# Instruction emission for the raw-engine two-block kernel: recorded per-engine queues replaced by one walk of the program per engine

A Trainium2 kernel in raw Bass, reviewed for correctness before it was run.

## The reference

~~~python
import jax, jax.numpy as jnp
from jax import lax
import numpy as np
import math
D_MODEL = 1024
BATCH = 1
SEQ = 256
DEPTH = 1
CONV_CH = D_MODEL
CONV_WIDTH = 31
N_HEADS = 16
HEAD_DIM = 64
ATTN_DIM = N_HEADS * HEAD_DIM
DILATION_GROUPS = ((128, 1), (512, 4), (2048, 16))
ATTN_BLOCK = 128
D_FF = 2816
FFN_CONV_WIDTH = 3
EPS = 1e-6
SPLITS = (2 * CONV_CH, 2 * CONV_CH + ATTN_DIM, 2 * CONV_CH + 2 * ATTN_DIM, 2 * CONV_CH + 3 * ATTN_DIM)
IN_COLS = 2 * CONV_CH + 3 * ATTN_DIM + 2 * D_MODEL
def rms_norm(x, g):
    xf = x.astype(jnp.float32)
    xf = xf * lax.rsqrt(jnp.mean(xf * xf, axis=-1, keepdims=True) + EPS)
    return (xf * g.astype(jnp.float32)).astype(x.dtype)
def causal_depthwise_conv(u, w, b):
    width, ch = w.shape
    out = lax.conv_general_dilated(
        u, w[:, None, :].astype(u.dtype), window_strides=(1,), padding=[(width - 1, 0)],
        dimension_numbers=('NWC', 'WIO', 'NWC'), feature_group_count=ch)
    return out + b.astype(u.dtype)
def alibi_slopes(n_heads):
    return 2.0 ** (-8.0 * jnp.arange(1, n_heads + 1, dtype=jnp.float32) / n_heads)
def dilated_window_attention(q, k, v, slopes, window, dilation):
    B, S, H, Dh = q.shape
    n_back = window // dilation
    L = S // dilation
    nb = -(-L // ATTN_BLOCK)
    Lp = nb * ATTN_BLOCK
    def to_sub(t):
        t = t.reshape(B, L, dilation, H, Dh).transpose(0, 2, 1, 3, 4).reshape(B * dilation, L, H, Dh)
        t = jnp.pad(t, ((0, 0), (0, Lp - L), (0, 0), (0, 0)))
        return t.reshape(B * dilation, nb, ATTN_BLOCK, H, Dh)
    def with_prev(t):
        prev = jnp.pad(t, ((0, 0), (1, 0), (0, 0), (0, 0), (0, 0)))[:, :-1]
        return jnp.concatenate([prev, t], axis=2)
    qb = to_sub(q)
    kc = with_prev(to_sub(k))
    vc = with_prev(to_sub(v))
    scores = jnp.einsum('nbqhd,nbkhd->nbhqk', qb, kc)
    steps = (jnp.arange(ATTN_BLOCK)[:, None] + ATTN_BLOCK) - jnp.arange(2 * ATTN_BLOCK)[None, :]
    valid = (steps >= 0) & (steps <= n_back)
    first_block = (jnp.arange(nb) == 0)[:, None, None]
    prev_cols = (jnp.arange(2 * ATTN_BLOCK) < ATTN_BLOCK)[None, None, :]
    valid = valid[None] & ~(first_block & prev_cols)
    dist = (steps * dilation).astype(jnp.float32)
    scores = scores - slopes[:, None, None] * dist
    scores = jnp.where(valid[None, :, None], scores, -jnp.inf)
    m = jnp.max(scores, axis=-1, keepdims=True)
    p = jnp.exp(scores - m)
    den = jnp.sum(p, axis=-1)
    o = jnp.einsum('nbhqk,nbkhd->nbqhd', p, vc) / jnp.swapaxes(den, 2, 3)[..., None]
    lse = jnp.swapaxes(m[..., 0] + jnp.log(den), 2, 3)
    def from_sub(t):
        rest = t.shape[3:]
        t = t.reshape(B, dilation, Lp, *rest)[:, :, :L]
        return jnp.swapaxes(t, 1, 2).reshape(B, S, *rest)
    return from_sub(o), from_sub(lse)
def first_inputs(seed: int = 0) -> dict:
    key = jax.random.key(seed)
    ks = jax.random.split(key, 18)
    f32 = jnp.float32
    def nrm(k, shape, scale):
        return jax.random.normal(k, shape, f32) * scale
    return {
        'x': nrm(ks[0], (BATCH, SEQ, D_MODEL), 1.0),
        'norm1_g': 1.0 + nrm(ks[1], (DEPTH, D_MODEL), 0.1),
        'w_in': nrm(ks[2], (DEPTH, D_MODEL, IN_COLS), D_MODEL ** -0.5),
        'gate_b': nrm(ks[3], (DEPTH, 2 * D_MODEL), 0.02),
        'conv_w': nrm(ks[4], (DEPTH, CONV_WIDTH, CONV_CH), CONV_WIDTH ** -0.5),
        'conv_b': nrm(ks[5], (DEPTH, CONV_CH), 0.02),
        'conv_norm_g': 1.0 + nrm(ks[6], (DEPTH, CONV_CH), 0.1),
        'w_conv_out': nrm(ks[7], (DEPTH, CONV_CH, D_MODEL), CONV_CH ** -0.5),
        'q_norm_g': 1.0 + nrm(ks[8], (DEPTH, HEAD_DIM), 0.1),
        'k_norm_g': 1.0 + nrm(ks[9], (DEPTH, HEAD_DIM), 0.1),
        'w_attn_out': nrm(ks[10], (DEPTH, ATTN_DIM, D_MODEL), ATTN_DIM ** -0.5),
        'w_out': nrm(ks[11], (DEPTH, D_MODEL, D_MODEL), D_MODEL ** -0.5),
        'norm2_g': 1.0 + nrm(ks[12], (DEPTH, D_MODEL), 0.1),
        'w_up': nrm(ks[13], (DEPTH, D_MODEL, 2 * D_FF), D_MODEL ** -0.5),
        'ffn_conv_w': nrm(ks[14], (DEPTH, FFN_CONV_WIDTH, 2 * D_FF), FFN_CONV_WIDTH ** -0.5),
        'ffn_conv_b': nrm(ks[15], (DEPTH, 2 * D_FF), 0.02),
        'w_down': nrm(ks[16], (DEPTH, D_FF, D_MODEL), D_FF ** -0.5),
    }
def first_block(x, norm1_g, w_in, gate_b, conv_w, conv_b, conv_norm_g, w_conv_out,
              q_norm_g, k_norm_g, w_attn_out, w_out, norm2_g, w_up, ffn_conv_w,
              ffn_conv_b, w_down):
    B, S, _ = x.shape
    slopes = alibi_slopes(N_HEADS)
    for l in range(DEPTH):
        h = rms_norm(x, norm1_g[l])
        z = h @ w_in[l].astype(h.dtype)
        glu_in, q, k, v, gate_logits = jnp.split(z, SPLITS, axis=-1)
        a_val, a_gate = jnp.split(glu_in, 2, axis=-1)
        a = a_val * jax.nn.sigmoid(a_gate)
        a = causal_depthwise_conv(a, conv_w[l], conv_b[l])
        a = jax.nn.silu(rms_norm(a, conv_norm_g[l]))
        y_a = a @ w_conv_out[l].astype(a.dtype)
        q = rms_norm(q.reshape(B, S, N_HEADS, HEAD_DIM), q_norm_g[l]).astype(jnp.float32) * HEAD_DIM ** -0.5
        k = rms_norm(k.reshape(B, S, N_HEADS, HEAD_DIM), k_norm_g[l]).astype(jnp.float32)
        v = v.reshape(B, S, N_HEADS, HEAD_DIM).astype(jnp.float32)
        outs, lses = [], []
        for window, dilation in DILATION_GROUPS:
            o_g, lse_g = dilated_window_attention(q, k, v, slopes, window, dilation)
            outs.append(o_g)
            lses.append(lse_g)
        mix = jax.nn.softmax(jnp.stack(lses), axis=0)
        o = jnp.einsum('gbsh,gbshd->bshd', mix, jnp.stack(outs))
        o = o.astype(x.dtype).reshape(B, S, ATTN_DIM)
        y_b = o @ w_attn_out[l].astype(o.dtype)
        g = jax.nn.sigmoid(gate_logits + gate_b[l].astype(gate_logits.dtype))
        g_a, g_b = jnp.split(g, 2, axis=-1)
        x = x + (g_a * y_a + g_b * y_b) @ w_out[l].astype(x.dtype)
        h = rms_norm(x, norm2_g[l])
        u = causal_depthwise_conv(h @ w_up[l].astype(h.dtype), ffn_conv_w[l], ffn_conv_b[l])
        u_val, u_gate = jnp.split(u, 2, axis=-1)
        x = x + (jax.nn.silu(u_gate) * u_val) @ w_down[l].astype(x.dtype)
    return x
MLA_HEADS = 8
MLA_NOPE_DIM = 64
MLA_ROPE_DIM = 32
MLA_QK_DIM = MLA_NOPE_DIM + MLA_ROPE_DIM
MLA_V_DIM = 64
MLA_WIDTH = MLA_HEADS * MLA_V_DIM
MLA_Q_RANK = 384
MLA_KV_RANK = 256
ROPE_THETA = 10000.0
Q_BLOCK = 128
GLA_HEADS = 4
GLA_DV = D_MODEL // 2
GLA_DK = GLA_DV // 2
GLA_HEAD_K = GLA_DK // GLA_HEADS
GLA_HEAD_V = GLA_DV // GLA_HEADS
GLA_GATE_RANK = 16
GLA_GATE_TAU = 16.0
GLA_CHUNK = 64
D_FF_2 = -(-8 * D_MODEL // (3 * 256)) * 256
NORM_EPS = 1e-6
IN_SIZES = (MLA_Q_RANK, MLA_KV_RANK, MLA_ROPE_DIM,
            GLA_DK, GLA_DK, GLA_DV, GLA_GATE_RANK, GLA_DV,
            D_MODEL, D_MODEL)
D_IN = sum(IN_SIZES)
def rmsnorm(x, w):
    xf = x.astype(jnp.float32)
    y = xf * lax.rsqrt(jnp.mean(xf * xf, axis=-1, keepdims=True) + NORM_EPS)
    return (y * w.astype(jnp.float32)).astype(x.dtype)
def rope_tables(positions):
    half = MLA_ROPE_DIM // 2
    inv = 1.0 / (ROPE_THETA ** (jnp.arange(half, dtype=jnp.float32) / half))
    ang = positions.astype(jnp.float32)[..., None] * inv
    return jnp.cos(ang), jnp.sin(ang)
def apply_rope(x, cos, sin):
    x1, x2 = jnp.split(x.astype(jnp.float32), 2, axis=-1)
    return jnp.concatenate([x1 * cos - x2 * sin, x2 * cos + x1 * sin], axis=-1).astype(x.dtype)
def mla(c_q, c_kv, k_rope, cos, sin, norm_cq, w_uq, norm_ckv, w_ukv):
    B, S, _ = c_q.shape
    H = MLA_HEADS
    q = (rmsnorm(c_q, norm_cq) @ w_uq).reshape(B, S, H, MLA_QK_DIM)
    q_nope, q_rope = q[..., :MLA_NOPE_DIM], q[..., MLA_NOPE_DIM:]
    q_rope = apply_rope(q_rope, cos[:, :, None], sin[:, :, None])
    kv = (rmsnorm(c_kv, norm_ckv) @ w_ukv).reshape(B, S, H, MLA_NOPE_DIM + MLA_V_DIM)
    k_nope, v = kv[..., :MLA_NOPE_DIM], kv[..., MLA_NOPE_DIM:]
    k_rope = apply_rope(k_rope, cos, sin)
    k = jnp.concatenate([k_nope, jnp.broadcast_to(k_rope[:, :, None], (B, S, H, MLA_ROPE_DIM)).astype(k_nope.dtype)], axis=-1)
    q = jnp.concatenate([q_nope, q_rope], axis=-1) * (MLA_QK_DIM ** -0.5)
    nb = S // Q_BLOCK
    q_blocks = q.reshape(B, nb, Q_BLOCK, H, MLA_QK_DIM).transpose(1, 0, 2, 3, 4)
    key_idx = jnp.arange(S)
    def attend(args):
        q_blk, start = args
        s = jnp.einsum('bqhd,bkhd->bhqk', q_blk, k).astype(jnp.float32)
        q_idx = start + jnp.arange(Q_BLOCK)
        mask = key_idx[None, :] <= q_idx[:, None]
        s = jnp.where(mask, s, -jnp.inf)
        p = jax.nn.softmax(s, axis=-1).astype(v.dtype)
        return jnp.einsum('bhqk,bkhd->bqhd', p, v)
    o = lax.map(attend, (q_blocks, jnp.arange(nb) * Q_BLOCK))
    return o.transpose(1, 0, 2, 3, 4).reshape(B, S, MLA_WIDTH)
def gla(q, k, v, g_lr, og, w_gate2, b_gate, norm_o):
    B, S, _ = q.shape
    H, C = GLA_HEADS, GLA_CHUNK
    n = S // C
    log_a = jax.nn.log_sigmoid((g_lr @ w_gate2 + b_gate).astype(jnp.float32)) / GLA_GATE_TAU
    def heads(t, d):
        return t.reshape(B, S, H, d).transpose(0, 2, 1, 3).astype(jnp.float32)
    def chunks(t):
        return t.reshape(B, H, n, C, t.shape[-1]).transpose(2, 0, 1, 3, 4)
    qh = heads(q, GLA_HEAD_K) * (GLA_HEAD_K ** -0.5)
    kh = heads(k, GLA_HEAD_K)
    vh = heads(v, GLA_HEAD_V)
    gh = heads(log_a, GLA_HEAD_K)
    bcum = jnp.cumsum(chunks(gh), axis=3)
    causal = jnp.tril(jnp.ones((C, C), dtype=bool))
    def step(state, xs):
        qc, kc, vc, bc = xs
        o_inter = jnp.einsum('bhcd,bhde->bhce', qc * jnp.exp(bc), state)
        diff = bc[:, :, :, None, :] - bc[:, :, None, :, :]
        decay = jnp.exp(jnp.where(causal[:, :, None], diff, -jnp.inf))
        attn = jnp.einsum('bhid,bhjd,bhijd->bhij', qc, kc, decay)
        o_intra = jnp.einsum('bhij,bhje->bhie', attn, vc)
        b_last = bc[:, :, -1:, :]
        k_dec = kc * jnp.exp(b_last - bc)
        state = jnp.exp(b_last[:, :, 0, :])[..., None] * state + jnp.einsum('bhcd,bhce->bhde', k_dec, vc)
        return state, o_inter + o_intra
    state0 = jnp.zeros((B, H, GLA_HEAD_K, GLA_HEAD_V), jnp.float32)
    _, o = lax.scan(step, state0, (chunks(qh), chunks(kh), chunks(vh), bcum))
    o = o.transpose(1, 0, 3, 2, 4).reshape(B, S, H, GLA_HEAD_V)
    o = rmsnorm(o, norm_o).reshape(B, S, GLA_DV)
    o = o * jax.nn.silu(og.astype(jnp.float32))
    return o.astype(q.dtype)
def second_inputs(seed: int = 0) -> dict:
    key = jax.random.key(seed)
    ks = jax.random.split(key, 24)
    L, D = DEPTH, D_MODEL
    def w(k, shape, fan_in):
        return jax.random.normal(k, shape, jnp.float32) * (fan_in ** -0.5)
    def gain(k, shape):
        return 1.0 + 0.02 * jax.random.normal(k, shape, jnp.float32)
    return {
        "x": jax.random.normal(ks[0], (BATCH, SEQ, D), jnp.float32),
        "positions": jnp.broadcast_to(jnp.arange(SEQ, dtype=jnp.int32), (BATCH, SEQ)),
        "ln_mix": gain(ks[1], (L, D)),
        "w_in": w(ks[2], (L, D, D_IN), D),
        "mla_norm_cq": gain(ks[3], (L, MLA_Q_RANK)),
        "mla_w_uq": w(ks[4], (L, MLA_Q_RANK, MLA_HEADS * MLA_QK_DIM), MLA_Q_RANK),
        "mla_norm_ckv": gain(ks[5], (L, MLA_KV_RANK)),
        "mla_w_ukv": w(ks[6], (L, MLA_KV_RANK, MLA_HEADS * (MLA_NOPE_DIM + MLA_V_DIM)), MLA_KV_RANK),
        "mla_w_o": w(ks[7], (L, MLA_WIDTH, D), MLA_WIDTH),
        "gla_w_gate2": w(ks[8], (L, GLA_GATE_RANK, GLA_DK), GLA_GATE_RANK),
        "gla_b_gate": 0.1 * jax.random.normal(ks[9], (L, GLA_DK), jnp.float32),
        "gla_norm": gain(ks[10], (L, GLA_HEAD_V)),
        "gla_w_o": w(ks[11], (L, GLA_DV, D), GLA_DV),
        "w_out": w(ks[12], (L, D, D), D),
        "ln_ffn": gain(ks[13], (L, D)),
        "ffn_w_gate": w(ks[14], (L, D, D_FF_2), D),
        "ffn_w_up": w(ks[15], (L, D, D_FF_2), D),
        "ffn_w_down": w(ks[16], (L, D_FF_2, D), D_FF_2),
        "final_norm": gain(ks[17], (D,)),
    }
def second_block(x, positions, ln_mix, w_in, mla_norm_cq, mla_w_uq, mla_norm_ckv, mla_w_ukv, mla_w_o,
              gla_w_gate2, gla_b_gate, gla_norm, gla_w_o, w_out, ln_ffn, ffn_w_gate, ffn_w_up,
              ffn_w_down, final_norm):
    offsets = np.cumsum(IN_SIZES)[:-1].tolist()
    cos, sin = rope_tables(positions)
    h = x
    for l in range(DEPTH):
        u = rmsnorm(h, ln_mix[l])
        z = u @ w_in[l]
        c_q, c_kv, k_rope, g_q, g_k, g_v, g_lr, g_og, gate_a, gate_b = jnp.split(z, offsets, axis=-1)
        y_a = mla(c_q, c_kv, k_rope, cos, sin, mla_norm_cq[l], mla_w_uq[l], mla_norm_ckv[l], mla_w_ukv[l]) @ mla_w_o[l]
        y_b = gla(g_q, g_k, g_v, g_lr, g_og, gla_w_gate2[l], gla_b_gate[l], gla_norm[l]) @ gla_w_o[l]
        mix = jax.nn.sigmoid(gate_a) * y_a + jax.nn.sigmoid(gate_b) * y_b
        h = h + mix @ w_out[l]
        u = rmsnorm(h, ln_ffn[l])
        h = h + (jax.nn.silu(u @ ffn_w_gate[l]) * (u @ ffn_w_up[l])) @ ffn_w_down[l]
    return rmsnorm(h, final_norm)
def setup_inputs(seed=0):
    out = dict(first_inputs(seed))
    for name, value in second_inputs(seed + 1).items():
        if name != "x":
            out[name + "_2"] = value
    return out
def reference(
    x, norm1_g, w_in, gate_b, conv_w, conv_b, conv_norm_g, w_conv_out, q_norm_g, k_norm_g,
    w_attn_out, w_out, norm2_g, w_up, ffn_conv_w, ffn_conv_b, w_down, positions_2, ln_mix_2,
    w_in_2, mla_norm_cq_2, mla_w_uq_2, mla_norm_ckv_2, mla_w_ukv_2, mla_w_o_2, gla_w_gate2_2,
    gla_b_gate_2, gla_norm_2, gla_w_o_2, w_out_2, ln_ffn_2, ffn_w_gate_2, ffn_w_up_2,
    ffn_w_down_2, final_norm_2,
):
    x = first_block(
        x, norm1_g, w_in, gate_b, conv_w, conv_b, conv_norm_g, w_conv_out, q_norm_g, k_norm_g,
        w_attn_out, w_out, norm2_g, w_up, ffn_conv_w, ffn_conv_b, w_down,
    )
    return second_block(
        x, positions_2, ln_mix_2, w_in_2, mla_norm_cq_2, mla_w_uq_2, mla_norm_ckv_2,
        mla_w_ukv_2, mla_w_o_2, gla_w_gate2_2, gla_b_gate_2, gla_norm_2, gla_w_o_2, w_out_2,
        ln_ffn_2, ffn_w_gate_2, ffn_w_up_2, ffn_w_down_2, final_norm_2,
    )
_drawn_inputs = setup_inputs
def setup_inputs(seed=0):
    import zlib
    import numpy as np
    out = dict(_drawn_inputs(seed))
    spreads = {}
    factors = {'gate_b': 8.0,
     'conv_b': 2.963,
     'q_norm_g': 3.24,
     'k_norm_g': 2.852,
     'ffn_conv_b': 3.359,
     'ln_mix_2': 4.66,
     'mla_norm_cq_2': 8.0,
     'mla_norm_ckv_2': 8.0,
     'gla_b_gate_2': 5.179,
     'gla_norm_2': 8.0,
     'ln_ffn_2': 13.862,
     'final_norm_2': 8.072}
    for name, (base, spread) in spreads.items():
        noise = np.random.default_rng([zlib.crc32(name.encode()), seed]).standard_normal(out[name].shape)
        drawn = base * np.exp(spread * noise) if base else spread * noise
        out[name] = __import__('jax').numpy.asarray(drawn.astype(out[name].dtype))
    for name, factor in factors.items():
        out[name] = (out[name] * factor).astype(out[name].dtype)
    return out
~~~

## The kernel before

This version passed the check below.

Parts that the change does not touch are left out, as marked.

~~~python
import types
from contextlib import ExitStack
import numpy as np
import concourse.bass as bass
from concourse import mybir
F32 = mybir.dt.float32
F32R = mybir.dt.float32r
I32 = mybir.dt.int32
ALU = mybir.AluOpType
ACT = mybir.ActivationFunctionType
AX = mybir.AxisListType
P = 128
S = 256
D = 1024
KD = D // P
FT = 22
NH = 16
MH = 8
CB = 8
CW = CB * P
NRAW = 5
NSL = 5
AHEAD = 3
EPS = 1e-6
NEG = -1e30
TWO_PI = 2.0 * np.pi
C1 = 6.28125
C2 = float(np.float32(np.round((TWO_PI - C1) * 2 ** 19) / 2 ** 19))
C3 = float(np.float32(TWO_PI - C1 - C2))
PI_F = 3.1415925
MAGIC = 12582912.0
LEVELS = (0, 32, 16, 8, 4, 2, 1)
def rng(a, n=P):
    return list(range(a, a + n))
def stream_jobs():
    jobs = []
    def add(key, name, cols, kt):
        jobs.append((key, name, cols, kt))
    for i in range(KD):
        add(("ag", i), "w_in", rng(1024 + i * P), KD)
        add(("av", i), "w_in", rng(i * P), KD)
    for n in range(2):
        add(("v", n), "w_in", rng(4096 + n * 512, 512), KD)
    for i in range(KD):
        add(("q", i), "w_in", rng(2048 + i * P), KD)
        add(("k", i), "w_in", rng(3072 + i * P), KD)
# ... lines 47 to 70 left out
        add(("gk", i), "w_in_2", rng(928 + i * P), KD)
    add(("gv", 0), "w_in_2", rng(1184, 512), KD)
    for i in range(4):
        add(("qn", i), "mla_w_uq_2", rng(192 * i, 64) + rng(192 * i + 96, 64), 3)
    for i in range(2):
        add(("qr", i), "mla_w_uq_2", sum((rng(96 * (4 * i + h) + 64, 32) for h in range(4)), []), 3)
        add(("qrs", i), "mla_w_uq_2",
            sum((rng(96 * (4 * i + h) + 80, 16) + rng(96 * (4 * i + h) + 64, 16) for h in range(4)), []), 3)
    for i in range(4):
        add(("kn", i), "mla_w_ukv_2", rng(256 * i, 64) + rng(256 * i + 128, 64), 2)
    add(("mv", 0), "mla_w_ukv_2", sum((rng(128 * h + 64, 64) for h in range(MH)), []), 2)
    for i in range(4):
        add(("og", i), "w_in_2", rng(1712 + i * P), KD)
    for i in range(16):
        add(("g2", i), "w_in_2", rng(2224 + i * P), KD)
    for i in range(KD):
        add(("mo", i), "mla_w_o_2", rng(i * P), 4)
    for i in range(KD):
        add(("go", i), "gla_w_o_2", rng(i * P), 4)
    for i in range(KD):
        add(("wo2", i), "w_out_2", rng(i * P), KD)
    for i in range(FT):
        add(("fg", i), "ffn_w_gate_2", rng(i * P), KD)
        add(("fu", i), "ffn_w_up_2", rng(i * P), KD)
    for i in range(KD):
        add(("fd", i), "ffn_w_down_2", rng(i * P), FT)
    return jobs
def place_jobs():
    at, out = 0, []
    for key, name, cols, kt in stream_jobs():
        w = len(cols) // P
        at += -at % w
        out.append((key, name, cols, kt, at))
        at += kt * w
    return out, -(-at // CB)
VECS = [("norm1_g", 8), ("gate_b", 16), ("conv_b", 8), ("conv_norm_g", 8), ("qg", 1), ("kg", 1),
        ("norm2_g", 8), ("ffn_conv_b", 44), ("ln_mix_2", 8), ("mla_norm_cq_2", 3), ("mla_norm_ckv_2", 2),
        ("gla_b_gate_2", 2), ("gla_norm_2", 1), ("ln_ffn_2", 8), ("final_norm_2", 8),
        ("conv_w", 31 * 8), ("ffn_conv_w", 3 * 44), ("inv", 1), ("sgn", 1), ("eps", 1), ("one", 1)]
def vec_at():
    at, out = 0, {}
    for n, w in VECS:
        out[n] = at
        at += w
    return out, at
def bound(f):
    cells = tuple(types.CellType(c.cell_contents) for c in f.__closure__ or ())
    return types.FunctionType(f.__code__, f.__globals__, f.__name__, f.__defaults__, cells)
class Queue:
    def __init__(self, sem, serial=False):
        self.sem, self.n, self.ops, self.seen, self.serial = sem, 0, [], {}, serial
    def wait(self, *marks):
        for m in marks:
            if m is None:
                continue
            sem, v, i = m
            if self.seen.get(i, 0) < v:
                self.seen[i] = v
                self.ops.append((None, sem, v))
        return self
    def do(self, f):
        self.ops.append((bound(f), None, 0))
    def mark(self, f):
        if self.serial:
            self.wait(self.last())
        self.n += 1
        self.ops.append((bound(f), self.sem, 1))
        return (self.sem, self.n, self.sem.name)
    def last(self):
        return (self.sem, self.n, self.sem.name) if self.n else None
    def run(self, eng):
        for f, sem, v in self.ops:
            if f is None:
                eng.wait_ge(sem, v)
            elif sem is None:
                f(eng)
            else:
                f(eng).then_inc(sem, v)
class Bank:
    def __init__(self, t):
        self.t, self.free, self.busy = t, [], False
class Banks:
    def __init__(self, ts):
        self.b, self.i = [Bank(t) for t in ts], 0
    def take(self):
        for _ in self.b:
            b = self.b[self.i]
            self.i = (self.i + 1) % len(self.b)
            if not b.busy:
                b.busy = True
                return b
        raise AssertionError("no free PSUM bank")
def give(bank, *marks):
    bank.free, bank.busy = list(marks), False
def two_blocks(nc, ws, x, vecs, pos, w_gate2, tabs, masks, out):
    V, NV = vec_at()
    placed, n_chunks = place_jobs()
    where = {key: (kt, at, len(cols) // P) for key, _, cols, kt, at in placed}
    used = set()
    with ExitStack() as ctx:
        def sem(name):
            return ctx.enter_context(nc.semaphore(name))
        def sb(c, name, shape, dt=F32):
            while name in used:
                name += "_"
            used.add(name)
            return c.enter_context(nc.sbuf_tensor(name, shape, dt))
        pe, act, dve = (Queue(sem(n)) for n in ("s_pe", "s_act", "s_dve"))
        pool = Queue(sem("s_pool"), serial=True)
        sp = Queue(sem("s_sp"))
        def dma(q, s, dst, src, n):
            q.ops.append((lambda e: e.dma_start(dst, src), s, 16))
            return (s, 16 * n, s.name)
        jb = Banks([ctx.enter_context(nc.psum_tensor(f"pj{i}", [P, 512], F32)) for i in range(3)])
        xb = Banks([ctx.enter_context(nc.psum_tensor(f"px{i}", [P, 512], F32)) for i in range(5)])
        raw = sb(ctx, "raw", [P, NRAW, CW])
        whi = sb(ctx, "whi", [P, NSL, CW], F32R)
        wlo = sb(ctx, "wlo", [P, NSL, CW], F32R)
        X = sb(ctx, "X", [P, KD, S])
        hh = sb(ctx, "hh", [P, KD, S], F32R)
        hl = sb(ctx, "hl", [P, KD, S], F32R)
        vc = sb(ctx, "vc", [P, NV])
        hb = sb(ctx, "hb", [P, 16])
        cw5 = sb(ctx, "cw5", [P, 31 * 8])
        qg8 = sb(ctx, "qg8", [P, 1])
        ones = sb(ctx, "ones", [P, P])
        bd = sb(ctx, "bd", [P, P])
        ident = sb(ctx, "ident", [P, P])
        rope = sb(ctx, "rope", [P, 4, S])
        wg2 = sb(ctx, "wg2", [16, S])
        caus = sb(ctx, "caus", [P, S])
        rst = sb(ctx, "rst", [P, 2, 512])
        sq = sb(ctx, "sq", [P, 4, S])
        def vec(name, i=0):
            return vc[:, V[name] + i:V[name] + i + 1]
        s_c = [sem(f"s_c{i}") for i in range(6)]
        m_x = dma(act, s_c[0], X[:, :, :], x.rearrange("p (k s) -> p k s", k=KD), 1)
        m_vc = dma(act, s_c[1], vc[:, :], vecs, 1)
        m_wg2 = dma(act, s_c[2], wg2[:, :], w_gate2, 1)
        m_caus = dma(act, s_c[3], caus[:, :], tabs[NH], 1)
        m_on = pool.mark(lambda e: e.memset(ones[:, :], 1.0))
        m_b0 = pool.mark(lambda e: e.memset(bd[:, :], 0.0))
        m_i0 = pool.mark(lambda e: e.memset(ident[:, :], 0.0))
        pool.wait(m_b0)
        pool.mark(lambda e: e.memset(bd[0:64, 0:64], 1.0))
        m_bd = pool.mark(lambda e: e.memset(bd[64:128, 64:128], 1.0))
        pool.wait(m_i0)
        m_id = pool.mark(lambda e: e.affine_select(out=ident[:, :], in_=ident[:, :], compare_op=ALU.not_equal,
                                                   fill=1.0, base=0, pattern=[[-1, P]], channel_multiplier=1))
        s_raw = [sem(f"s_raw{i}") for i in range(NRAW)]
        m_raw, m_hi, m_lo, m_used = {}, {}, {}, {}
        state = {"load": 0, "prep": 0}
        def load():
            c = state["load"]
            if c >= n_chunks:
                return
            if c >= NRAW:
                sp.wait(m_hi[c - NRAW], m_lo[c - NRAW])
            m_raw[c] = dma(sp, s_raw[c % NRAW], raw[:, c % NRAW, :], ws[c], c // NRAW + 1)
            state["load"] += 1
        def prep():
# ... lines 232 to 247 left out
        ends, aside = {}, []
        for key, (kt, at, w) in where.items():
            for b in range(at, at + kt * w, w):
                ends[b // CB] = (key, b)
        def job(key, xh, xl, ready):
            kt, at, w = where[key]
            banks = [jb.take() for _ in range(1 if w == 1 else 2)]
            for b in banks:
                pe.wait(*b.free)
            pe.wait(*ready)
            for k in range(kt):
# ... lines 259 to 264 left out
                H, L = whi[:, h, o:o + w * P], wlo[:, h, o:o + w * P]
                final = ends[c] == (key, blk)
                if w == 1:
                    trio = [(banks[0].t[:, 0:S], H, xh[k]), (banks[0].t[:, 0:S], H, xl[k]), (banks[0].t[:, 0:S], L, xh[k])]
                else:
                    trio = []
                    for t in range(2):
# ... lines 272 to 274 left out
                for n, (o_, a_, b_) in enumerate(trio):
                    f = (lambda e, o_=o_, a_=a_, b_=b_, s_=(k == 0 and n % 3 == 0), p_=(k == kt - 1 and n % 3 == 2):
                         e.matmul(o_, a_, b_, start=s_, stop=p_))
                    if n == len(trio) - 1 and (final or k == kt - 1):
                        m = pe.mark(f)
                        if final:
                            m_used[c] = m
                    else:
                        pe.do(f)
            for f in aside:
                f()
            return banks, m
        def split(src, hi, lo, ready):
            act.wait(*ready)
            m1 = act.mark(lambda e: e.activation(hi, src, ACT.Copy))
            dve.wait(m1, *ready)
            return dve.mark(lambda e: e.tensor_tensor(lo, src, hi, ALU.subtract))
        sqm = [None] * 4
        state["sq"] = 0
        lnm = [None] * 2
        state["ln"] = 0
        def sum_squares(tiles, ready, bank, col, w, wmark, first):
            for i, t in enumerate(tiles):
                j = state["sq"] % 4
                state["sq"] += 1
                pool_or = pool if i % 3 == 2 else dve
                pool_or.wait(sqm[j], *ready)
                m = pool_or.mark(lambda e, j=j, t=t: e.tensor_tensor(sq[:, j, :], t, t, ALU.mult))
                pe.wait(m, wmark, *bank.free)
                sqm[j] = m2 = pe.mark(lambda e, i=i, j=j: e.matmul(
                    bank.t[:, col:col + S], w, sq[:, j, :], start=(first and i == 0), stop=(i == len(tiles) - 1),
                    skip_group_check=True))
            return m2
        def rstd(bank, n, cols, m):
            j = state["ln"] % 2
            state["ln"] += 1
            L = R = rst[:, j, 0:cols]
            act.wait(m, m_vc)
            if lnm[j] is not None:
                act.wait(*lnm[j])
            m1 = act.mark(lambda e: e.activation(L, bank.t[:, 0:cols], ACT.Ln, bias=vec("eps"), scale=1.0 / n))
# ... lines 316 to 318 left out
            return R, m2, j
        def norm(src, nt, g, hi, lo, ready, war=()):
            b = xb.take()
            m = sum_squares([src[:, i, :] for i in range(nt)], ready, b, 0, ones[:, :], m_on, True)
            R, mr, j = rstd(b, nt * P, S, m)
            marks = []
            for i in range(nt):
# ... lines 326 to 329 left out
                m1 = dve.mark(lambda e, i=i, t=t: e.scalar_tensor_tensor(
                    out=t, in0=src[:, i, :], scalar=vec(g, i), in1=R, op0=ALU.mult, op1=ALU.mult))
                act.wait(*war)
                sqm[k] = m3 = split(t, hi[:, i, :], lo[:, i, :], [m1])
                marks.append(m3)
            lnm[j] = (m1,)
            return marks
# ... lines 337 to 340 left out
        def fence():
            return [q.last() for q in (pe, act, dve, pool)]
        def attention(c, heads, qk, vt, table, hi, lo, fill, ready, sS, sT, war=()):
            sP = sb(c, "sP", [P, 3, 384])
# ... lines 345 to 348 left out
            def scores(h):
                b = xb.take()
                pe.wait(*b.free, *ready)
                parts = qk(h)
                n = 2 * len(parts)
                i = 0
                for q, k, marks in parts:
                    pe.wait(*marks)
                    for (o, a, b_) in ((b.t[:, 0:S], q[:, P:S], k[:, 0:S]), (b.t[:, S:S + P], q[:, 0:P], k[:, 0:P])):
                        i += 1
                        f = (lambda e, o=o, a=a, b_=b_, s_=(i == 1), p_=(i >= n - 1):
                             e.matmul(o, a, b_, start=s_, stop=p_, skip_group_check=True))
                        if i == n:
                            m = pe.mark(f)
                        else:
                            pe.do(f)
                bank_s[h] = (b, m)
# ... lines 366 to 391 left out
            def turn(h):
                j, b = h % 3, xb.take()
                pe.wait(m_nrm[h], m_id, *b.free)
                pe.do(lambda e: e.transpose(b.t[:, 0:P], sP[:, j, S:384], ident[:, :]))
# ... lines 396 to 400 left out
            def values(h):
                j, o = h % 2, 64 * (h % 2)
                if h % 2 == 0:
                    opair[h // 2] = xb.take()
                b = opair[h // 2]
                pe.wait(m_ptc[h], *b.free)
                pe.do(lambda e: e.matmul(b.t[o:o + 64, 0:S], vt[:, 0, 64 * h:64 * h + 64], sT[:, j, 0:S],
                                         start=True, stop=False, skip_group_check=True))
                m_pv[h] = pe.mark(lambda e: e.matmul(b.t[o:o + 64, P:S], vt[:, 1, 64 * h:64 * h + 64],
                                                     sT[:, j, S:384], start=False, stop=True, skip_group_check=True))
                if h % 2:
                    i = h // 2
# ... lines 413 to 435 left out
        with ExitStack() as c:
            Q = sb(c, "Q", [P, KD, S])
            K = sb(c, "K", [P, KD, S])
            VT = sb(c, "VT", [P, 2, D])
            GA = sb(c, "GA", [P, KD, S])
            GB = sb(c, "GB", [P, KD, S])
            CI = sb(c, "CI", [P, KD, S + 30])
            CA = sb(c, "CA", [P, KD, S])
# ... lines 444 to 449 left out
            H = [hh[:, i, :] for i in range(KD)]
            L = [hl[:, i, :] for i in range(KD)]
            m_z = pool.mark(lambda e: e.memset(CI[:, :, 0:30], 0.0))
            conv_m = {}
            sgm = [None] * 3
            def conv_dve(i):
                m = None
                for j in range(31):
                    a, w = CI[:, i, j:j + S], cw5[:, j * 8 + i:j * 8 + i + 1]
                    dve.wait(m_ci[i], m_z, m_cw, m)
                    if j == 0:
                        m = dve.mark(lambda e: e.tensor_scalar(CA[:, i, :], a, w, vec("conv_b", i), ALU.mult, ALU.add))
                    else:
                        m = dve.mark(lambda e: e.scalar_tensor_tensor(
                            out=CA[:, i, :], in0=a, scalar=w, in1=CA[:, i, :], op0=ALU.mult, op1=ALU.add))
# ... lines 465 to 467 left out
            def conv_two(i):
                m = None
                for j in range(31):
# ... lines 471 to 475 left out
                    else:
                        act.wait(ctm[k])
                        m1 = act.mark(lambda e: e.activation(ct[:, k, :], a, ACT.Copy, scale=w))
                        pool.wait(m1, m)
                        ctm[k] = m = pool.mark(lambda e: e.tensor_tensor(CA[:, i, :], CA[:, i, :], ct[:, k, :], ALU.add))
                    yield
                conv_m[i] = m
            class Work:
                def __init__(self, side):
                    self.side, self.chains = side, []
                def some(self, n):
# ... lines 487 to 543 left out
            def gate_job(n):
# ... lines 545 to 547 left out
                G = GA if n < 8 else GB
# ... lines 549 to 554 left out
            def table1(h):
                if h >= 3:
                    sp.wait(tbf[h - 3])
                m = dma(sp, s_tb[h % 3], tb[:, h % 3, :], tabs[h], h // 3 + 1)
                def rel(mm):
# ... lines 560 to 566 left out
            M = GB
            m_m = {}
            OH = [oh[:, i, :] for i in range(KD)]
            OL = [ol[:, i, :] for i in range(KD)]
# ... lines 571 to 622 left out
        def ffn(keys_g, keys_u, keys_d, with_conv, m_xr, wall, g):
            with ExitStack() as c:
# ... lines 625 to 630 left out
                dve.wait(*wall)
                pool.wait(*wall)
                m_h = norm(X, KD, g, hh, hl, m_xr)
                m_f = []
# ... lines 635 to 657 left out
                def finish(i, mg, mv):
                    j = i % 3
                    act.wait(mg, fr.get(("t", i - 3)))
                    mt = act.mark(lambda e: e.activation(tt[:, j, :], ug[:, j, :], ACT.Tanh, scale=0.5))
                    pool.wait(mt, mv, mg)
                    mp = pool.mark(lambda e: e.tensor_tensor(uv[:, j, :], uv[:, j, :], ug[:, j, :], ALU.mult))
                    dve.wait(mp, mt)
# ... lines 665 to 679 left out
                FH = [fh[:, i, :] for i in range(FT)]
                FL = [fl[:, i, :] for i in range(FT)]
# ... lines 682 to 687 left out
        with ExitStack() as c:
# ... lines 689 to 697 left out
            GA = sb(c, "GA2", [P, KD, S])
            GB = sb(c, "GB2", [P, KD, S])
# ... lines 700 to 719 left out
            dve.wait(*wall)
            pool.wait(*wall)
            m_h = norm(X, KD, "ln_mix_2", hh, hl, m_x2)
            s_m = [sem("s_m0"), sem("s_m1")]
# ... lines 724 to 726 left out
            m_cm0 = pool.mark(lambda e: e.memset(cm, 1.0))
            pool.wait(m_cm0)
            m_cm = pool.mark(lambda e: e.memset(cm.rearrange("p (a b) -> p a b", b=64)[:, :, 0:1], 0.0))
            ang, kf, r0, r1 = eb[:, 0, 0:S], eb[:, 0, S:2 * S], eb[:, 1, 0:S], eb[:, 1, S:2 * S]
# ... lines 731 to 749 left out
            m_rope = step(lambda e: e.tensor_scalar(rope[:, 2:4, :], rope[:, 0:2, :], 96.0 ** -0.5, None, ALU.mult), a4)
            def copy_out(key, xh, xl, ready, dst, scale=1.0, extra=()):
                banks, m = job(key, xh, xl, ready)
                act.wait(m, *extra)
# ... lines 754 to 759 left out
            for i in range(2):
                m_cc.append(copy_out(("ckv", i), H, L, [], cc[:, 3 + i, :]))
            def roped(k1, k2, xh, xl, ready, dst, cs, sn, n):
                b1, m1 = job(k1, xh, xl, ready)
                dve.wait(m1, m_rope)
# ... lines 765 to 784 left out
            for t in range(2):
                act.wait(m)
                m1 = act.mark(lambda e, t=t, b=banks[t].t: e.activation(gv[:, t, :], b[:, :], ACT.Copy))
                give(banks[t], m1)
                m_gv.append(m1)
            CH = [ch[:, i, :] for i in range(5)]
            CL = [cl[:, i, :] for i in range(5)]
# ... lines 792 to 800 left out
            for t in range(2):
                act.wait(m)
                m1 = act.mark(lambda e, t=t, b=banks[t].t: e.activation(mv_[:, t, :], b[:, :], ACT.Copy))
                give(banks[t], m1)
                m_mv.append(m1)
            gx, ge = eb[:, 0, :], eb[:, 1, :]
            b = xb.take()
            pe.wait(m_glr, m_wg2, *b.free)
            pe.do(lambda e: e.matmul(b.t[:, 0:S], wg2[:, 0:P], glr[0:16, :], start=True, stop=True, skip_group_check=True))
            m = pe.mark(lambda e: e.matmul(b.t[:, S:2 * S], wg2[:, P:2 * P], glr[0:16, :], start=False, stop=True,
                                           skip_group_check=True))
            dve.wait(m, a3)
            for i in range(2):
# ... lines 814 to 831 left out
            def pair_products(q_, k_, ready):
                bs = [xb.take(), xb.take()]
                pe.wait(*ready, *bs[0].free, *bs[1].free)
                for par in range(2):
                    o = 64 * par
                    for n in range(4):
                        p_, t = n // 2, n % 2
                        f = (lambda e, n=n, o=o, p_=p_, t=t, b=bs[par].t: e.matmul(
                            b[:, n * P:n * P + P], k_[o:o + 64, p_, t * P:t * P + P], q_[o:o + 64, p_, t * P:t * P + P],
                            start=(n == 0), stop=True, skip_group_check=True))
                        if n == 3:
                            m = pe.mark(f)
                        else:
                            pe.do(f)
                return bs, m
            def level(n):
# ... lines 848 to 850 left out
                else:
                    E = eb[:, n % 2, :]
# ... lines 853 to 859 left out
                    l3 = act.mark(lambda e: e.activation(E, E, ACT.Exp, scale=-1.0 / 16))
                    pool.wait(l3, m_gk[1], *gst["pe"])
                    l5 = pool.mark(lambda e: e.tensor_tensor(kLf, gkf, E, ALU.mult))
                    l4 = step(lambda e: e.tensor_tensor(qLf, gqf, E, ALU.mult), l3, m_gq[1], *rfree.values(), *gst["pe"])
                    gst["e"][n % 2] = [l4, l5]
# ... lines 865 to 867 left out
            def level_add():
                n, bs, m = gst["b"]
                mb = msk[:, n:n + 1, :].to_broadcast([P, 4, P])
                for par in range(2):
                    bt = bs[par].t[:, :].rearrange("p (a i) -> p a i", a=4)
                    if n == 0:
                        g = step(lambda e: e.tensor_tensor(at[:, par, :].rearrange("p (a i) -> p a i", a=4), bt, mb,
                                                           ALU.mult), m, m_msk)
                        gst["acc"][par] = g
                    else:
                        g = step(lambda e: e.tensor_tensor(tmp[:, par, :].rearrange("p (a i) -> p a i", a=4), bt, mb,
                                                           ALU.mult), m, m_msk, gst["tmp"].get(par))
                        pool.wait(g, gst["acc"][par])
                        gst["acc"][par] = gst["tmp"][par] = pool.mark(lambda e: e.tensor_tensor(
                            at[:, par, :], at[:, par, :], tmp[:, par, :], ALU.add))
                    give(bs[par], g)
            def decays():
                E, E2 = eb[:, 0, :], eb[:, 1, :]
                bv = bcf.rearrange("p (n w) -> p n w", w=64)
                Ev = E.rearrange("p (n w) -> p n w", w=64)
                last = bv[:, :, 63:64]
                l1 = step(lambda e: e.tensor_tensor(Ev, bv, last.to_broadcast([P, 8, 64]), ALU.subtract), m_bc, *gst["e"][0])
                act.wait(l1)
                l2 = act.mark(lambda e: e.activation(E, E, ACT.Exp, scale=-1.0 / 16))
                l3 = step(lambda e: e.tensor_tensor(kLf, gkf, E, ALU.mult), l2, *gst["pe"])
                b = xb.take()
                pe.wait(l3, m_id, *b.free)
                for t in range(2):
# ... lines 896 to 904 left out
                act.mark(lambda e: e.activation(ebl[:, :, :].rearrange("p a c -> p (a c)"),
                                                last.rearrange("p n w -> p (n w)"), ACT.Exp, scale=1.0 / 16))
                l6 = act.last()
                l7 = step(lambda e: e.tensor_tensor(qLf, gqf, E2, ALU.mult), l5, *gst["pe"])
                prev = None
                for ci in range(3):
                    o, t = 64 * (ci % 2), ci // 2
                    b = xb.take()
                    pe.wait(l4, *m_gv, *b.free)
                    for p_ in range(2):
                        f = lambda e, p_=p_, o=o, t=t, b=b: e.matmul(
                            b.t[:, p_ * S:p_ * S + S], kd[o:o + 64, t, p_ * P:p_ * P + P],
                            gv[o:o + 64, t, p_ * S:p_ * S + S], start=(p_ == 0), stop=True, skip_group_check=True)
                        m = pe.mark(f)
                    for p_ in range(2):
                        for hf in range(2):
                            r = slice(64 * hf, 64 * hf + 64)
                            U = b.t[r, p_ * S + hf * P:p_ * S + hf * P + P]
                            if ci == 0:
                                g = step(lambda e, r=r, p_=p_, U=U: e.tensor_copy(st[r, 0, p_, :], U), m)
                            else:
                                g = step(lambda e, r=r, p_=p_, U=U, ci=ci: e.scalar_tensor_tensor(
                                    out=st[r, ci, p_, :], in0=st[r, ci - 1, p_, :], scalar=ebl[r, p_, ci:ci + 1], in1=U,
# ... lines 928 to 931 left out
            def gla_out():
                prev, l7 = gst["st"]
                bs = [xb.take(), xb.take()]
                pe.wait(prev, l7, gst["acc"][0], gst["acc"][1], *m_gv, *bs[0].free, *bs[1].free)
                marks = []
                for par in range(2):
                    b, o = bs[par].t, 64 * par
                    for p_ in range(2):
                        h = 2 * p_ + par
                        for t in range(2):
                            pe.do(lambda e, b=b, p_=p_, t=t, h=h, par=par: e.matmul(
                                b[:, p_ * S + t * P:p_ * S + t * P + P], gv[:, t, h * P:h * P + P],
                                at[:, par, (2 * p_ + t) * P:(2 * p_ + t) * P + P],
                                start=(p_ == 0 and t == 0), stop=False, skip_group_check=True))
                    for p_ in range(2):
                        for ci in range(1, 4):
                            f = (lambda e, b=b, p_=p_, o=o, ci=ci: e.matmul(
                                b[:, p_ * S + ci * 64:p_ * S + ci * 64 + 64], st[o:o + 64, ci - 1, p_, :],
                                qL[o:o + 64, p_, ci * 64:ci * 64 + 64], start=False, stop=True, skip_group_check=True))
                            m = pe.mark(f)
                    for p_ in range(2):
                        h = 2 * p_ + par
                        act.wait(m)
                        marks.append((h, act.mark(lambda e, b=b, h=h, p_=p_: e.activation(
                            go_[:, h, :], b[:, p_ * S:p_ * S + S], ACT.Copy))))
                    give(bs[par], marks[-1][1])
                gst["o"] = dict(marks)
            def gla_norm():
                for pr in range(2):
                    b = xb.take()
                    for n in range(2):
                        h = 2 * pr + n
                        m = sum_squares([go_[:, h, :]], [gst["o"][h]], b, n * S, ones[:, :], m_on, n == 0)
                    R, mr, j = rstd(b, P, 512, m)
                    for n in range(2):
# ... lines 967 to 972 left out
                        dve.wait(*uq_done)
                        m_g.append(split(go_[:, h, :], ch[:, h, :], cl[:, h, :], [g2]))
                    lnm[j] = (g1,)
            m_og, m_g = {}, []
            uq_done = [pe.last()]
            level(0)
            for i in range(4):
# ... lines 980 to 987 left out
                m_og[i] = step(lambda e, i=i: e.tensor_scalar(og[:, i, :], og[:, i, :], 0.5, None, ALU.mult), m2)
                level_add() if i == 0 else None
            m_gate = {}
            def gate2(n):
                banks, m = job(("g2", n), H, L, [])
                G = GA if n < 8 else GB
# ... lines 994 to 1013 left out
            def qk2(h):
                o, j, o2, j2 = 64 * (h % 2), h // 2, 32 * (h % 4), h // 4
                return [(qn[o:o + 64, j, :], kn[o:o + 64, j, :], [m_q[j], m_k[j]]),
                        (qr[o2:o2 + 32, j2, :], krp[o2:o2 + 32, :], [m_qr[j2], m_kr])]
            m_o = attention(c, MH, qk2, mv_, table2, ah, al, lambda n: some_gates(1), m_mv,
                            cc[:, :, :].rearrange("p a s -> p (a s)")[:, 0:1152].rearrange("p (a s) -> p a s", a=3),
                            eb[:, :, :].rearrange("p a s -> p (a s)")[:, 0:768].rearrange("p (a s) -> p a s", a=2),
                            [gst["st"][1]])
            some_gates(16)
            m_ya, m_mix = {}, []
            OH, OL = [ah[:, i, :] for i in range(4)], [al[:, i, :] for i in range(4)]
            for i in range(KD):
                banks, m = job(("mo", i), OH, OL, m_o)
                m_ya[i] = step(lambda e, i=i, b=banks[0].t: e.scalar_tensor_tensor(
                    out=GA[:, i, :], in0=GA[:, i, :], scalar=1.0, in1=b[:, 0:S], op0=ALU.add, op1=ALU.mult), m, m_gate[i])
                give(banks[0], m_ya[i])
            h_done = pe.last()
            for i in range(KD):
                banks, m = job(("go", i), CH[0:4], CL[0:4], m_g)
                m1 = step(lambda e, i=i, b=banks[0].t: e.scalar_tensor_tensor(
                    out=GB[:, i, :], in0=GB[:, i, :], scalar=1.0, in1=b[:, 0:S], op0=ALU.add, op1=ALU.mult), m, m_gate[8 + i])
                give(banks[0], m1)
                m2 = step(lambda e, i=i: e.tensor_tensor(GA[:, i, :], GA[:, i, :], GB[:, i, :], ALU.add), m1, m_ya[i])
                act.wait(h_done)
                dve.wait(h_done)
                m_mix.append(split(GA[:, i, :], hh[:, i, :], hl[:, i, :], [m2]))
            m_xr = []
            for i in range(KD):
                banks, m = job(("wo2", i), H, L, m_mix)
                m_xr.append(add_residual(i, banks, m))
            wall = fence()
        m_x4, wall = ffn("fg", "fu", "fd", False, m_xr, wall, "ln_ffn_2")
        b = xb.take()
        m = sum_squares([X[:, i, :] for i in range(KD)], m_x4, b, 0, ones[:, :], m_on, True)
        R, mr, j = rstd(b, D, S, m)
        s_o = sem("s_o")
        outv = out.rearrange("p (k s) -> p k s", k=KD)
        for i in range(KD):
            dve.wait(mr)
            m1 = dve.mark(lambda e, i=i: e.scalar_tensor_tensor(
                out=X[:, i, :], in0=X[:, i, :], scalar=vec("final_norm_2", i), in1=R, op0=ALU.mult, op1=ALU.mult))
            if i % 2:
                sp.wait(m1)
                mo = dma(sp, s_o, outv[:, i - 1:i + 1, :], X[:, i - 1:i + 1, :], i // 2 + 1)
        sp.wait(mo)
        block = ctx.enter_context(nc.Block())
        @block.tensor
        def _(e):
            pe.run(e)
        @block.scalar
        def _(e):
            act.run(e)
        @block.vector
        def _(e):
            dve.run(e)
        @block.gpsimd
        def _(e):
            pool.run(e)
        @block.sync
        def _(e):
            sp.run(e)
def shape_constants():
    p = np.arange(P)[:, None]
    d = P + p - np.arange(S)[None, :]
    count = ((d >= 0) & (d <= 128)).astype(np.float64) + ((d >= 0) & (d % 4 == 0)) + ((d >= 0) & (d % 16 == 0))
    with np.errstate(divide="ignore"):
        lc = np.where(count > 0, np.log(np.maximum(count, 1)), NEG)
    tabs = np.empty((NH + 1, P, S), np.float32)
    for h in range(NH):
        slope = 2.0 ** (-8.0 * (h + 1) / NH)
        tabs[h] = np.where(count > 0, lc - slope * d, NEG)
    tabs[NH] = np.where(d >= 0, 0.0, NEG)
    j, i = np.arange(P)[:, None], np.arange(P)[None, :]
    ms = np.zeros((P, 7, P), np.float32)
    for n, s in enumerate(LEVELS):
        if s == 0:
            ms[:, n] = j == i
        else:
            ms[:, n] = (j // (2 * s) == i // (2 * s)) & (j % (2 * s) < s) & (i % (2 * s) >= s)
    half = np.arange(16, dtype=np.float32) / np.float32(16)
    inv = (np.float32(1.0) / (np.float32(10000.0) ** half)).astype(np.float32)
    q = np.arange(P)
    return tabs, ms.reshape(P, 7 * P), inv[q % 16], np.where(q % 32 < 16, -1.0, 1.0).astype(np.float32)
def kernel(**inputs):
    import concourse.bacc as bacc
    from concourse.bass_utils import run_bass_kernel_spmd
    a = {k: np.ascontiguousarray(v) for k, v in inputs.items()}
    placed, n_chunks = place_jobs()
    ws = np.zeros((n_chunks, P, CW), np.float32)
    for _, name, cols, kt, at in placed:
        w = a[name][0]
        n = len(cols)
        for k in range(kt):
            b = at + k * (n // P)
            o = b % CB * P
            ws[b // CB, :, o:o + n] = w[k * P:(k + 1) * P][:, cols]
    tabs, ms, inv, sgn = shape_constants()
    V, NV = vec_at()
    vecs = np.zeros((P, NV), np.float32)
    def put(name, rows):
        vecs[:, V[name]:V[name] + rows.shape[0]] = rows.T
    for name in ("norm1_g", "gate_b", "conv_b", "conv_norm_g", "norm2_g", "ffn_conv_b", "ln_mix_2", "mla_norm_cq_2",
                 "mla_norm_ckv_2", "gla_b_gate_2", "gla_norm_2", "ln_ffn_2", "final_norm_2", "conv_w", "ffn_conv_w"):
        put(name, a[name].reshape(-1, P))
    put("qg", np.concatenate([a["q_norm_g"][0]] * 2)[None])
    put("kg", np.concatenate([a["k_norm_g"][0]] * 2)[None])
    put("inv", inv[None])
    put("sgn", sgn[None])
    put("eps", np.full((1, P), EPS, np.float32))
    put("one", np.ones((1, P), np.float32))
    xs = np.ascontiguousarray(a["x"][0].T.reshape(KD, P, S).transpose(1, 0, 2).reshape(P, KD * S))
    feed = {
        "ws": ws, "xs": xs, "vecs": vecs,
        "pos": np.ascontiguousarray(np.broadcast_to(a["positions_2"].reshape(1, S), (P, S))),
        "wgate": a["gla_w_gate2_2"][0], "tabs": tabs, "lmask": ms,
    }
    nc = bacc.Bacc("TRN2", target_bir_lowering=False, num_devices=1)
    args = [nc.dram_tensor(n, v.shape, mybir.dt.from_np(v.dtype), kind="ExternalInput").ap() for n, v in feed.items()]
    out = nc.dram_tensor("out", (P, KD * S), F32, kind="ExternalOutput").ap()
    two_blocks(nc, args[0], args[1], args[2], args[3], args[4], args[5], args[6], out)
    r = run_bass_kernel_spmd(nc, [feed], core_ids=[0])
    y = r.results[0]["out"]
    return np.ascontiguousarray(y.reshape(P, KD, S).transpose(2, 1, 0).reshape(1, S, D))
~~~

## The change

The kernel used to record every instruction as a closure in a per-engine queue and replay the queues inside the engine block. This version drops the recording and the closure copying. The whole program text becomes a function `walk`, which is called once per engine and emits an instruction at once when its queue belongs to that engine. For the other queues it only advances the counters. Semaphores, SBUF tensors and PSUM banks are created in the first walk and found again by name in the later ones.

~~~diff
--- before.py
+++ after.py
@@ -1,5 +1,4 @@
-import types
 from contextlib import ExitStack
 import numpy as np
 import concourse.bass as bass
 from concourse import mybir
@@ -112,41 +111,36 @@
     for n, w in VECS:
         out[n] = at
         at += w
     return out, at
-def bound(f):
-    cells = tuple(types.CellType(c.cell_contents) for c in f.__closure__ or ())
-    return types.FunctionType(f.__code__, f.__globals__, f.__name__, f.__defaults__, cells)
 class Queue:
-    def __init__(self, sem, serial=False):
-        self.sem, self.n, self.ops, self.seen, self.serial = sem, 0, [], {}, serial
+    def __init__(self, eng, sem, serial=False):
+        self.eng, self.sem, self.n, self.seen, self.serial = eng, sem, 0, {}, serial
     def wait(self, *marks):
         for m in marks:
             if m is None:
                 continue
             sem, v, i = m
             if self.seen.get(i, 0) < v:
                 self.seen[i] = v
-                self.ops.append((None, sem, v))
-        return self
+                if self.eng is not None:
+                    self.eng.wait_ge(sem, v)
     def do(self, f):
-        self.ops.append((bound(f), None, 0))
+        if self.eng is not None:
+            f(self.eng)
     def mark(self, f):
         if self.serial:
             self.wait(self.last())
         self.n += 1
-        self.ops.append((bound(f), self.sem, 1))
-        return (self.sem, self.n, self.sem.name)
+        if self.eng is not None:
+            f(self.eng).then_inc(self.sem, 1)
+        return self.last()
     def last(self):
         return (self.sem, self.n, self.sem.name) if self.n else None
-    def run(self, eng):
-        for f, sem, v in self.ops:
-            if f is None:
-                eng.wait_ge(sem, v)
-            elif sem is None:
-                f(eng)
-            else:
-                f(eng).then_inc(sem, v)
+    def dma(self, s, dst, src, n):
+        if self.eng is not None:
+            self.eng.dma_start(dst, src).then_inc(s, 16)
+        return (s, 16 * n, s.name)
 class Bank:
     def __init__(self, t):
         self.t, self.free, self.busy = t, [], False
 class Banks:
@@ -165,25 +159,32 @@
 def two_blocks(nc, ws, x, vecs, pos, w_gate2, tabs, masks, out):
     V, NV = vec_at()
     placed, n_chunks = place_jobs()
     where = {key: (kt, at, len(cols) // P) for key, _, cols, kt, at in placed}
-    used = set()
-    with ExitStack() as ctx:
-        def sem(name):
-            return ctx.enter_context(nc.semaphore(name))
-        def sb(c, name, shape, dt=F32):
+    made = {}
+    def walk(block_engine, who):
+        used = set()
+        ctx = ExitStack() if made else outer
+        def once(name, make):
             while name in used:
                 name += "_"
             used.add(name)
-            return c.enter_context(nc.sbuf_tensor(name, shape, dt))
-        pe, act, dve = (Queue(sem(n)) for n in ("s_pe", "s_act", "s_dve"))
-        pool = Queue(sem("s_pool"), serial=True)
-        sp = Queue(sem("s_sp"))
+            if name not in made:
+                made[name] = make(name)
+            return made[name]
+        def sem(name):
+            return once(name, lambda n: outer.enter_context(nc.semaphore(n)))
+        def sb(c, name, shape, dt=F32):
+            return once(name, lambda n: c.enter_context(nc.sbuf_tensor(n, shape, dt)))
+        def psum(name):
+            return once(name, lambda n: outer.enter_context(nc.psum_tensor(n, [P, 512], F32)))
+        def queue(name, serial=False):
+            return Queue(block_engine if who == name else None, sem(name), serial)
+        pe, act, dve, pool, sp = queue("s_pe"), queue("s_act"), queue("s_dve"), queue("s_pool", True), queue("s_sp")
         def dma(q, s, dst, src, n):
-            q.ops.append((lambda e: e.dma_start(dst, src), s, 16))
-            return (s, 16 * n, s.name)
-        jb = Banks([ctx.enter_context(nc.psum_tensor(f"pj{i}", [P, 512], F32)) for i in range(3)])
-        xb = Banks([ctx.enter_context(nc.psum_tensor(f"px{i}", [P, 512], F32)) for i in range(5)])
+            return q.dma(s, dst, src, n)
+        jb = Banks([psum(f"pj{i}") for i in range(3)])
+        xb = Banks([psum(f"px{i}") for i in range(5)])
         raw = sb(ctx, "raw", [P, NRAW, CW])
         whi = sb(ctx, "whi", [P, NSL, CW], F32R)
         wlo = sb(ctx, "wlo", [P, NSL, CW], F32R)
         X = sb(ctx, "X", [P, KD, S])
@@ -1055,30 +1056,30 @@
             if i % 2:
                 sp.wait(m1)
                 mo = dma(sp, s_o, outv[:, i - 1:i + 1, :], X[:, i - 1:i + 1, :], i // 2 + 1)
         sp.wait(mo)
-        block = ctx.enter_context(nc.Block())
+    with ExitStack() as outer:
+        block = outer.enter_context(nc.Block())
         @block.tensor
         def _(e):
-            pe.run(e)
+            walk(e, "s_pe")
         @block.scalar
         def _(e):
-            act.run(e)
+            walk(e, "s_act")
         @block.vector
         def _(e):
-            dve.run(e)
+            walk(e, "s_dve")
         @block.gpsimd
         def _(e):
-            pool.run(e)
+            walk(e, "s_pool")
         @block.sync
         def _(e):
-            sp.run(e)
+            walk(e, "s_sp")
 def shape_constants():
     p = np.arange(P)[:, None]
     d = P + p - np.arange(S)[None, :]
     count = ((d >= 0) & (d <= 128)).astype(np.float64) + ((d >= 0) & (d % 4 == 0)) + ((d >= 0) & (d % 16 == 0))
-    with np.errstate(divide="ignore"):
-        lc = np.where(count > 0, np.log(np.maximum(count, 1)), NEG)
+    lc = np.where(count > 0, np.log(np.maximum(count, 1)), NEG)
     tabs = np.empty((NH + 1, P, S), np.float32)
     for h in range(NH):
         slope = 2.0 ** (-8.0 * (h + 1) / NH)
         tabs[h] = np.where(count > 0, lc - slope * d, NEG)
~~~

## The check

The check is the build for the chip, then a run in the instruction-level simulator with its race detector on. The run must end, and the outputs must be finite and agree with the reference within bounds. The ways it can end:

A. it passes
B. a data race: two accesses to the same memory (SBUF, PSUM or DRAM) that nothing orders, a PSUM bank conflict among them
C. a semaphore race: a wait that different increments can meet, or an increment or clear that is not ordered with a wait and can change what the wait sees
D. deadlock or hang: instructions wait on each other for ever, whether the build finds the cycle, the simulator stops, or the run times out
E. NaN or inf turns up in an output or on the way
F. wrong values: finite, but they differ from the reference by more than the check allows
G. a read of memory that was never written or still holds another tile's data, or an access out of bounds
H. the build refuses the kernel: no space, an operand or instruction that the hardware rules do not allow, or a check of the builder such as low-precision accumulation
I. the chip stops the program with an error

## The review, before the run

The data path is untouched. What must hold is that five walks produce the same five instruction streams, and the same counts and addresses, as one recording did.

**Counts and waits.** `mark` runs `self.n += 1` whether or not `eng` is None, and `wait` updates `self.seen` before it tests `eng`. A mark taken on a silent queue therefore has the same value as on the engine that emits it. The serial pool queue still waits on `self.last()` before each mark. `dma` returns `16 * n` in every walk and increments once, in the owning engine's walk. No increment is doubled: each queue has a non-None engine in exactly one call, by `who == name` with the five names `s_pe` to `s_sp`.

**State between walks.** `used`, `state`, `m_raw`, `m_hi`, `m_used`, `sqm`, `lnm`, `Banks` and the generators are all created inside `walk`, so each walk starts fresh. `V`, `placed`, `n_chunks`, `where` and `made` are shared. `where` is only read in the lines shown. Bank rotation depends on `take` and `give`, which do not look at `eng`, so all walks pick the same banks.

**Names.** `once` applies the same underscore rule in the same order each time. A second `ffn` call gets the same suffixed names in every walk. Semaphores and tensors now share one name space, but a clash only adds a suffix, the same one every time.

**Addresses.** In the first walk `ctx` is `outer` and inner scopes use their own `c`, so allocation and release follow the old order. Later walks use handles whose scope has closed. The old version did that for every scoped tensor, because `run` came after the scopes had ended. Reuse of scoped SBUF between phases is still ordered by `fence()` and `wall`.

**Closures.** `bound` froze the cells at append time. The function is now called at that moment, so it sees the same values. This also covers lambdas such as `lambda e: e.activation(E, E, ...)`.

**DMA reuse.** A raw slot is loaded again only after `sp.wait(m_hi[c - NRAW], m_lo[c - NRAW])`. With five slots and five semaphores, the value 16·(c//5+1) can be met only by that slot's loads. `s_o` receives four DMAs, and the last wait is for all 64.

**PSUM.** `b.free` marks and start flags are unchanged. The Trainium skill's PSUM page asks for ordering by bank and quadrant; the same marks still give it.

**Scoping in Python.** The body is now a nested function, so assigning a parameter such as `x`, `pos` or `out` inside it would make that name local. The lines shown only read them. `wait` no longer returns `self`, and no shown call chains on it.

**Host constants.** Dropping `np.errstate` is harmless, because the logarithm is taken of `np.maximum(count, 1)`.

**Least trusted place.** `block = outer.enter_context(nc.Block())` now comes before the semaphores and tensors, so they are released before the block closes. Before, the block closed first. If releasing a semaphore emitted a clear, there would be a semaphore race at the end. Nothing in the code shows release to be more than bookkeeping. If the block defers its functions to its own exit, the stack simply unwinds the new entries afterwards. All waits and increments are already inside the engine streams, and no further semaphore is taken after the walks.

The streams come out instruction for instruction as before, so numerics, initialisation and ordering carry over from the passing version.

Chances: A 75%, B 3%, C 8%, D 4%, E 0.5%, F 1%, G 2%, H 6%, I 0.5%.

Forecast: A.

## The result

The version passed the check.

## Why

The old kernel recorded each instruction once and replayed five lists. The new one runs the whole program text five times and keeps one engine's instructions each time. It holds only if the five runs agree on every count, name and choice.

**Counts.** In `mark`, `self.n += 1` stands outside `if self.eng is not None`. In the tensor walk the vector queue is silent, yet its marks still rise. A `pe.wait(m)` on a vector mark thus carries the number that the vector walk will reach. Had the increment moved under the test, every silent queue would stay at `n = 0` and `last()` would return `None`. `wait` skips `None`, so waits on marks of other compute engines would vanish, and the accesses they order would race. `dma` returns `16 * n` from its argument, so it does not depend on the walk either.

**Names.** `used = set()` is local to `walk`, while `made` is outside it. The second walk meets the same names in the same order and gets the same handles. With `used` outside, the second walk would find `s_pe` taken and create `s_pe_`. The eight PSUM tensors of the first walk already fill all eight banks, so the second walk's `pj0_` would find no space. Even with space, each engine would own private semaphores, and a wait would look at one that no other engine raises.

**State.** `state = {"load": 0, "prep": 0}`, the mark dictionaries and both `Banks` objects are created inside `walk`. Had `state` outlived a walk, a later one would start with `state["load"]` at `n_chunks` and `load` would return at once. If that later walk were the sync engine's, it would emit no weight load, if the build did not stop first on a mark that the fresh dictionaries lack. Bank choice depends only on `self.i` and `busy`, never on the engine.

**Closures.** `bound` froze loop variables because the function ran much later. `f(self.eng)` now runs at the call, before any variable can change. Keeping deferred calls while dropping `bound` would have handed late values to lambdas such as those in `conv_dve`, which read `a` and `w` from the loop over `j`.

**Addresses.** Only the first walk enters tensors: `made` is empty there, so `ctx` is `outer`, and inner tensors enter and leave `c` in the old order. Later walks slice handles whose scope is closed, as the old replay also did. Phases that share bytes are still ordered by `fence()` and `wall`.

**DMA slots.** `sp.wait(m_hi[c - NRAW], m_lo[c - NRAW])` still stands before each reload. The four output transfers on `s_o` reach 64, which is what the last wait asks for.

**Scope order.** The block is now entered before the semaphores and tensors. The pass shows that this does no harm in the build and the simulator. It does not show whether the block calls its functions at once or at its exit, nor what a release emits.

The evidence is two passing versions. The slips named here are read from the code and not run. The left-out lines are covered by the pass, not by reading.

## On a chip

A chip run of this version is not run. By the code, the compute and DMA streams should match the earlier version's; what the new release order of semaphores and block leaves at the kernel's tail is not shown. The Trainium skill's VectorE page describes hangs between Vector instructions that no wait separates, and nothing shown says whether the simulator models them.

## The review in hindsight

The forecast was right. The deciding step was "A mark taken on a silent queue therefore has the same value as on the engine that emits it", joined with the check that `used` and `state` are fresh in each walk while `made` is shared. Those together carry the argument.

The least trusted place was well chosen, since the block's position is the one structural difference that a comparison of streams does not cover. It was closed by "Nothing in the code shows release to be more than bookkeeping", which is an absence and not a line of code. The pass settles the outcome there, not the mechanism.

One gap is real. The conclusion "The streams come out instruction for instruction as before" also needs that no left-out line reads the removed `ops` list or `run`. The scheduling class `Work` is mostly left out, and the review did not mark this as an assumption. The left-out lines are untouched, so none of them can test the new `eng` or `who`. The pass shows that nothing broke there.

## What to carry to other kernels

When a recorded program becomes one walk per engine, sort every variable into two groups: counters, cursors, marks and rotations must start anew in each walk, and semaphores, SBUF tensors and PSUM tensors must be the same objects in all of them. Check that every counter advances also where nothing is emitted. Then check that no choice in the walk depends on which engine is live. Before a freezing helper for closures is dropped, check that each closure is called on the spot or binds its changing values itself.
